# A change to a kernel

A Trainium2 kernel in raw Bass. Each change is traced through the code before it is run; then its result is given, and at the end why.

## The inputs

From the reference program:

~~~python
D_MODEL = 1024
BATCH = 1
SEQ = 512
DEPTH = 1
GRID_W = 64
CTX_LEN = 256
D_A = D_MODEL
HEAD_A = 64
H_A = D_A // HEAD_A
R_W = 64
R_A = 64
R_G = 128
SHIFT_W = 3
GN_EPS = 64e-5
D_B = D_MODEL
CHUNK = 128
G_B = 8
C_B = D_B // G_B
N_EXP = 16
CAP_FACTOR = 2
D_FF = 2 * D_MODEL
N_RWKV = 3 * D_A + 2 * R_W + 2 * R_A + R_G
N_IN = N_RWKV + 2 * D_B + 2 * D_MODEL
ALPHA = (2 * DEPTH) ** 0.25
BETA = (8 * DEPTH) ** -0.25
LN_EPS = 1e-5
_first_inputs = first_inputs
_narrow_inputs = first_inputs
DEPTH_2 = 2
N_EVEN = (DEPTH_2 + 1) // 2
N_ODD = DEPTH_2 // 2
EPS = 1e-6
DA_HEADS = 4
DA_HEAD_DIM = 64
DA_WIDTH = DA_HEADS * 2 * DA_HEAD_DIM
Q_BLOCK = 128
T5_BUCKETS = 32
T5_MAX_DIST = 128
LRU_WIDTH = D_MODEL // 2
LRU_BLOCKS = 8
LRU_BLOCK = LRU_WIDTH // LRU_BLOCKS
CONV_W = 4
CONV_PAD = (2, 1)
LRU_C = 8.0
EVEN_IN = 4 * DA_WIDTH + 2 * LRU_WIDTH
EVEN_MIX = DA_WIDTH + LRU_WIDTH
NA_HEADS = 16
NA_HEAD_DIM = 64
NA_WIDTH = NA_HEADS * NA_HEAD_DIM
NA_WIN_R = 8
NA_WIN_C = 16
def setup_inputs(seed=0):
    out = dict(first_inputs(seed))
    for name, value in second_inputs(seed + 1).items():
        if name != "x":
            out[name + "_2"] = value
    return out
def setup_inputs(seed=0):
    import zlib
    import numpy as np
    out = dict(_drawn_inputs(seed))
    spreads = {}
    factors = {'ada_b_2': 6.959,
     'norm_g_2': 8.0,
     'final_g_2': 8.519,
     't5_table_2': 8.0,
     'da_lam_2': 8.0,
     'da_subln_g_2': 8.0,
     'lru_conv_b_2': 8.0,
     'lru_w_a_2': 3.358,
     'lru_b_a_2': 47.69,
     'lru_b_x_2': 8.0,
     'na_rpb_2': 8.0}
    for name, (base, spread) in spreads.items():
        noise = np.random.default_rng([zlib.crc32(name.encode()), seed]).standard_normal(out[name].shape)
        drawn = base * np.exp(spread * noise) if base else spread * noise
        out[name] = __import__('jax').numpy.asarray(drawn.astype(out[name].dtype))
    for name, factor in factors.items():
        out[name] = (out[name] * factor).astype(out[name].dtype)
    return out
~~~

## The kernel

This version passes the check below. Parts that the changes do not touch are left out, as marked.

~~~python
from contextlib import ExitStack
import concourse.bass as bass
import numpy as np
from concourse import mybir
F32 = mybir.dt.float32
ALU = mybir.AluOpType
ACT = mybir.ActivationFunctionType
AX = mybir.AxisListType
P = 128
T, TC, D = 512, 256, 1024
TA = T + TC
KT = D // P
NX, NC_ = T // P, TC // P
NT = NX + NC_
HEAD = 64
# ... lines 16 to 19 left out
N_EXP, CAP, D_FF = 16, 64, 2048
class Steps:
    def __init__(self, eng, sem, base=0):
        self.eng, self.sem, self.base, self.n = eng, sem, base, 0
    def then(self, ins):
        self.n += 1
        return ins.then_inc(self.sem, 1)
    def settle(self):
        self.eng.wait_ge(self.sem, self.base + self.n)
    def last(self, ins):
        self.then(ins)
        self.settle()
class Core:
    def __init__(self, nc, A, stack):
        self.nc, self.A, self.stack = nc, A, stack
        self.bank = [stack.enter_context(nc.psum_tensor(f"bank{i}", [P, 512], F32)) for i in range(8)]
        self.ident = self.sb("ident", [P, P])
# ... lines 37 to 45 left out
    def hold(self, eng, name):
        eng.sem_inc(self.held[name], 1)
    def sb(self, name, shape, stack=None):
        return (stack or self.stack).enter_context(self.nc.sbuf_tensor(name, shape, F32))
    def sem(self, name):
        return self.nc.alloc_semaphore(name)
# ... lines 52 to 57 left out
def stage_constants(k):
    nc, A = k.nc, k.A
    zeroed, loaded, turned, copied = (k.sem("const_" + x) for x in "zeroed loaded turned copied".split())
# ... lines 61 to 112 left out
        self.used, self.row_moved, self.turned, self.added = (k.sem(f"{name}_{x}") for x in "used row_moved turned added".split())
# ... lines 114 to 152 left out
def stage_modulated_norm(k, hT):
    nc, A = k.nc, k.A
    RING = 4
    names = "c_in x_in pad_made c_silu sel_made stats std normed turned moved_x moved_c scaled".split()
    S = {n: k.sem("n1_" + n) for n in names}
    own_d, own_p = k.sem("n1_dve"), k.sem("n1_pool")
# ... lines 159 to 240 left out
    for dst, z, n in parts:
        own.then(dve.tensor_scalar(dst, z, w[1], None, ALU.mult))
    own.settle()
    for dst, z, n in parts:
        own.then(dve.scalar_tensor_tensor(dst[:, 1:n], z[:, 0:n - 1], w[0], dst[:, 1:n], ALU.mult, ALU.add))
    own.settle()
    for dst, z, n in parts:
# ... lines 248 to 251 left out
    loaded, mm, shift_done = (k.sem("lr_" + x) for x in "loaded mm shift_done".split())
# ... lines 253 to 296 left out
def scan_masks(k, s):
    nc = k.nc
    m = dict(
        cum=k.sb("m_cum", [P, 2, P], s),
        pair=k.sb("m_pair", [P, 2, P], s),
# ... lines 302 to 304 left out
    made = k.sem("mask_made")
# ... lines 306 to 344 left out
def stage_scan(k, hT, th, da, sg, ya, spare):
    nc, A = k.nc, k.A
    bank = k.bank
# ... lines 348 to 351 left out
    S = {n: k.sem("scan_" + n) for n in names}
    own_d, own_p = k.sem("scan_dve"), k.sem("scan_pool")
    OWN_D, OWN_P = 23, 13
    start_at_one(nc, S)
    with ExitStack() as s:
# ... lines 357 to 385 left out
        X = k.sb("X", [P, 2, 2, 2, P], s)
# ... lines 387 to 413 left out
        def _(sp):
# ... lines 415 to 429 left out
            def columns(j):
                for i in range(3):
                    load(wj[:, :, i, :], w_rkv[:, :, i, j, :], "w_loaded")
# ... lines 433 to 449 left out
        def _(pe):
# ... lines 451 to 526 left out
            half = [slice(0, HEAD), slice(HEAD, P)]
# ... lines 528 to 571 left out
            def project(j, piece):
                b, i, lo, n, o = GEMMS[piece // 2]
                if piece == 0:
                    pe.wait_ge(S["w_loaded"], 1 + (j + 1) * 48)
                    pe.wait_ge(S["sig_done"], 1 + j * 3 + 3)
                    pe.wait_ge(S["a_done"], 1 + j * 3 + 3)
                for c in range(4 * (piece % 2), 4 * (piece % 2) + 4):
                    last = mm(bank[b][:, o:o + n], wj[:, c, i, :], hT[:, c, lo:lo + n], start=(c == 0), stop=(c == KT - 1))
                if piece % 2:
                    last.then_inc(S["gemm"], 1)
# ... lines 582 to 785 left out
        def _(pool):
            tt = pool.tensor_tensor
# ... lines 788 to 814 left out
        def _(dve):
            tt, stt, ts = dve.tensor_tensor, dve.scalar_tensor_tensor, dve.tensor_scalar
# ... lines 817 to 841 left out
            with dve.Fori(0, KT) as j:
# ... lines 843 to 898 left out
                def mask(n, l):
# ... lines 900 to 931 left out
                        dve.tensor_copy(pm[:, i, 0, :], bank[4 + i][:, 0:P]).then_inc(S["p_done"], 1)
# ... lines 933 to 955 left out
def stage_merge(k, hT, ya, x1):
    nc, A = k.nc, k.A
    bank = k.bank
    RING = 3
# ... lines 960 to 974 left out
    S = {n: k.sem("mg_" + n) for n in names}
    w_loaded = [k.sem(f"mg_w{i}") for i in range(RING)]
    own_d = k.sem("mg_dve")
    with ExitStack() as s, nc.Block() as block:
# ... lines 979 to 1066 left out
        def _(act):
            for i, (kind, n, _) in enumerate(outs):
# ... lines 1069 to 1071 left out
                if kind == "v":
                    dst, fn = v[:, n % NX, n // NX * 512:n // NX * 512 + 512], ACT.Gelu
                elif kind == "u":
                    dst, fn = u[:, n, :], ACT.Gelu
                else:
                    dst, fn = gates[:, n, :], ACT.Sigmoid
# ... lines 1078 to 1142 left out
def norm_rows(dve, own, x, st, mv, rs, stats, std, n_std, center=True):
# ... lines 1144 to 1151 left out
EX_RING = 6
EX_CHUNKS = 4 * (D_FF // 512) + 2 * (D_FF // 512)
# ... lines 1154 to 1162 left out
def stage_route(k, x1, xn, aff, rank, sc2, ring, w_in):
    nc, A, bank = k.nc, k.A, k.bank
    names = "w_in stats std normed turned moved logits shifted e_done aff_done a_turned a_moved stored spread lt_made".split()
    S = {n: k.sem("rt_" + n) for n in names}
    own_d, own_p = k.sem("rt_dve"), k.sem("rt_pool")
    affinity = nc.dram_tensor("affinity_dram", [N_EXP, T], F32).ap()
    with ExitStack() as s, nc.Block() as block:
        w = k.sb("router_w", [P, KT, N_EXP], s)
        hT = k.sb("h2T", [P, KT, T], s)
# ... lines 1172 to 1175 left out
        top = k.sb("rt_top", [P, NX], s)
        total = k.sb("rt_total", [P, NX], s)
# ... lines 1178 to 1197 left out
        def _(act):
            act.wait_ge(S["stats"], NX + 1)
            act.activation(rs[:], mv[:, :, 1], ACT.Sqrt, bias=eps[:, 0:1]).then_inc(S["std"], 1)
            for j in range(0, KT, 2):
                act.wait_ge(S["turned"], j + 1)
                act.activation(hT[:, j, :], bank[j % 4][:], ACT.Identity, scale=sc2[:, j:j + 1],
                               bias=k.mod[:, 3 * KT + j, 0:1]).then_inc(S["moved"], 1)
# ... lines 1205 to 1213 left out
        def _(pe):
            for j in range(KT):
                if j >= 4:
                    pe.wait_ge(S["moved" if j % 2 == 0 else "normed"], (j // 2 - 1) if j % 2 == 0 else NX + j // 2 - 1)
# ... lines 1218 to 1221 left out
                last.then_inc(S["turned"], 1)
            pe.wait_ge(S["w_in"], 16)
            pe.wait_ge(S["moved"], KT // 2)
# ... lines 1225 to 1229 left out
            last.then_inc(S["logits"], 1)
# ... lines 1231 to 1236 left out
        def _(dve):
# ... lines 1238 to 1244 left out
            for j in range(1, KT, 2):
                dve.wait_ge(S["turned"], j + 1)
                dve.tensor_scalar(hT[:, j, :], bank[j % 4][:], sc2[:, j:j + 1], k.mod[:, 3 * KT + j, 0:1],
                                  ALU.mult, ALU.add).then_inc(S["normed"], 1)
            dve.wait_ge(S["logits"], 1)
            logits = bank[4][:, 0:NX * N_EXP].rearrange("p (n e) -> p n e", n=NX)
# ... lines 1251 to 1253 left out
            dve.wait_ge(S["e_done"], NX)
# ... lines 1255 to 1277 left out
def stage_experts(k, x1, xn, aff, rank, sc2, ring, w_in):
    nc, A, bank = k.nc, k.A, k.bank
    PAIRS, RING, CHUNKS, NF = N_EXP // 2, EX_RING, EX_CHUNKS, D_FF // 512
# ... lines 1281 to 1283 left out
    S = {n: k.sem("ex_" + n) for n in names}
    used = k.sem("ex_used")
    silu_done = k.sem("ex_silu_done")
    own_d = k.sem("ex_dve")
# ... lines 1288 to 1290 left out
    with ExitStack() as s, nc.Block() as block:
# ... lines 1292 to 1311 left out
        def _(sp):
# ... lines 1313 to 1325 left out
            sp.wait_ge(used, PAIRS * CHUNKS)
# ... lines 1327 to 1409 left out
        def _(act):
            with act.Fori(0, PAIRS) as q:
                for half in range(2):
                    act.wait_ge(S["gathered"], 1 + q * 2 + half + 1)
# ... lines 1414 to 1418 left out
                for f in range(NF):
                    act.wait_ge(used, q * CHUNKS + 4 * f + 2)
                    act.wait_ge(S["hid_made"], 1 + (q * NF + f - 1 if f else q * NF))
                    act.activation(sil[:, f % 2, :], bank[f % 2][:], ACT.Silu).then_inc(silu_done, 1)
                    if f:
                        act.wait_ge(S["hid_turned"], 1 + q * NF + f)
                        act.activation(hidT[:, 4 * f - 4:4 * f, :].rearrange("p a c -> p (a c)"), bank[4][:],
                                       ACT.Copy).then_inc(S["hidT_made"], 1)
                act.wait_ge(S["hid_turned"], 1 + q * NF + NF)
                act.activation(hidT[:, 4 * NF - 4:4 * NF, :].rearrange("p a c -> p (a c)"), bank[4][:],
                               ACT.Copy).then_inc(S["hidT_made"], 1)
                act.wait_ge(used, q * CHUNKS + CHUNKS)
                for h in range(2):
                    act.activation(y[:, 512 * h:512 * h + 512], bank[5 + h][:], ACT.Copy).then_inc(S["y_moved"], 1)
            act.wait_ge(S["stats"], 1 + NX + 1)
            act.activation(rs[:], mv[:, :, 1], ACT.Sqrt, bias=eps[:, 0:1]).then_inc(S["std"], 1)
        @block.vector
        def _(dve):
# ... lines 1437 to 1474 left out
            dve.wait_ge(S["added"], 1 + 8 * PAIRS)
# ... lines 1476 to 1492 left out
DA_HEADS, LRU_C, LAM_INIT = 4, 8.0, 0.8 - 0.6
# ... lines 1494 to 1499 left out
def stage_rms_mod(k, x, hT, layer):
    nc, bank = k.nc, k.bank
    base = 48 + 24 * layer
    S = {n: k.sem(f"rms{layer}_" + n) for n in "eps_made square std normed turned moved_d moved_a gain_made".split()}
    own_d = k.sem(f"rms{layer}_dve")
    with ExitStack() as s, nc.Block() as block:
# ... lines 1506 to 1510 left out
        def _(act):
            for n in range(NX):
                act.activation(xn[:, n, :], x[:, n, :], ACT.Square, accum_out=ss[:, n:n + 1]).then_inc(S["square"], 1)
            act.wait_ge(S["square"], NX)
            act.wait_ge(S["eps_made"], 1)
            act.activation(ss[:], ss[:], ACT.Sqrt, scale=1.0 / D, bias=eps[:, 0:1]).then_inc(S["std"], 1)
            act.wait_ge(S["gain_made"], 1)
            for j in range(0, KT, 2):
                act.wait_ge(S["turned"], j + 1)
                act.activation(hT[:, j, :], bank[j % 4][:], ACT.Identity, scale=gain[:, j:j + 1],
                               bias=k.mod[:, base + j, 2:3]).then_inc(S["moved_a"], 1)
        @block.tensor
        def _(pe):
            for j in range(KT):
# ... lines 1525 to 1530 left out
                last.then_inc(S["turned"], 1)
        @block.vector
        def _(dve):
# ... lines 1534 to 1542 left out
            for j in range(1, KT, 2):
                dve.wait_ge(S["turned"], j + 1)
                dve.tensor_scalar(hT[:, j, :], bank[j % 4][:], gain[:, j:j + 1], k.mod[:, base + j, 2:3],
                                  ALU.mult, ALU.add).then_inc(S["moved_d"], 1)
def stage_project_out(k, mixT, x, w_out, layer):
    nc, bank = k.nc, k.bank
    base = 48 + 24 * layer + 2 * KT
    S = {n: k.sem(f"po{layer}_" + n) for n in "w0_in w1_in diag_made row_mm row_moved made gated".split()}
    own_d = k.sem(f"po{layer}_dve")
    with ExitStack() as s, nc.Block() as block:
# ... lines 1553 to 1577 left out
        def _(dve):
            own = Steps(dve, own_d)
            for j in range(KT):
                dve.tensor_scalar(diag[:, j, :], k.ident[:], k.mod[:, base + j, 2:3], None, ALU.mult).then_inc(S["diag_made"], 1)
# ... lines 1582 to 1592 left out
def stage_even_mixer(k, hT, mixT):
    nc, A, bank = k.nc, k.A, k.bank
# ... lines 1595 to 1597 left out
    S = {n: k.sem("ev_" + n) for n in names}
    w_loaded = [k.sem(f"ev_w{i}") for i in range(6)]
    own_d, own_p = k.sem("ev_dve"), k.sem("ev_pool")
    OWN_D, OWN_P = 27, 3
# ... lines 1602 to 1606 left out
    with ExitStack() as s, nc.Block() as block:
# ... lines 1608 to 1610 left out
        bias = k.sb("t5_bias", [P, DA_HEADS, 7 * P], s)
# ... lines 1612 to 1624 left out
        kk = k.sb("ev_k", [P, T], s)
# ... lines 1626 to 1635 left out
        top = k.sb("ev_top", [P, 2, 2], s)
        total = k.sb("ev_total", [P, 2, 2], s)
# ... lines 1638 to 1644 left out
        def _(sp):
# ... lines 1646 to 1650 left out
            sp.dma_start(skew[:], bass.AP(bias_rows, 0, [[1, P], [2 * T, DA_HEADS], [1, 7 * P]])).then_inc(S["bias_in"], 16)
            sp.wait_ge(S["bd_zeroed"], 1 + 1)
            with sp.Fori(0, 4) as j:
                sp.wait_ge(S["proj"], 1 + j * 6)
# ... lines 1655 to 1694 left out
        def _(pe):
            mm = pe.matmul
            with pe.Fori(0, 4) as j:
                pe.wait_ge(S["gates_done"], 1 + j * 4)
                pe.wait_ge(S["scored"], 1 + j * 8)
                for i, c in enumerate((4, 5, 0, 1, 2, 3)):
# ... lines 1701 to 1708 left out
                    last.then_inc(S["proj"], 1)
# ... lines 1710 to 1716 left out
                def score(n):
                    if n == 0:
                        pe.wait_ge(S["qkv_moved"], 1 + j * 3 + 3)
                        pe.wait_ge(S["ga_moved"], 1 + j + 1)
                    else:
                        pe.wait_ge(S["scored"], 1 + j * 8 + 2 * max(n - 1, 0))
                    for m in range(2):
                        h = slice(HEAD * m, HEAD * m + HEAD)
                        mm(bank[2 + 2 * (n % 2) + m][:], q[h, n * P:n * P + P], kk[h, :], start=True, stop=True).then_inc(S["logits"], 1)
                def turn(n):
                    pe.wait_ge(S["attn_done"], 1 + j * 4 + n + 1)
                    if n == 0:
                        pe.wait_ge(S["gates_done"], 1 + j * 4 + 4)
                    else:
                        pe.wait_ge(S["attnT_moved"], 1 + j * 4 + n)
                    for c in range(NX):
                        last = pe.transpose(bank[6][:, c * P:c * P + P], attn[:, n % 2, c * P:c * P + P], k.ident[:])
                    last.then_inc(S["attn_turned"], 1)
                def values(n):
                    pe.wait_ge(S["attnT_moved"], 1 + j * 4 + n + 1)
                    for c in range(NX):
                        last = mm(bank[7][:, n * P:n * P + P], attnT[:, n % 2, c * P:c * P + P], v[:, c, :],
                                  start=(c == 0), stop=(c == NX - 1))
                    last.then_inc(S["pv"], 1)
# ... lines 1741 to 1752 left out
        def _(act):
            f = act.activation
            act.wait_ge(S["prep"], 1 + 1)
            f(lam2[:], lam2[:], ACT.Exp).then_inc(S["small_in"], 1)
            act.wait_ge(S["prep"], 1 + 2)
            f(sp_t[:, 1, :], sp_t[:, 0, :], ACT.Exp, scale=-1.0).then_inc(S["small_in"], 1)
            act.wait_ge(S["prep"], 1 + 3)
            f(sp_t[:, 3, :], sp_t[:, 2, :], ACT.Ln).then_inc(S["small_in"], 1)
            with act.Fori(0, 4) as j:
                act.wait_ge(S["proj"], 1 + j * 6 + 1)
                act.wait_ge(S["conv_done"], 1 + j)
                f(xp[:, 2:2 + T], bank[0][:], ACT.Copy).then_inc(S["xb_moved"], 1)
                act.wait_ge(S["proj"], 1 + j * 6 + 2)
                act.wait_ge(S["b_mixed"], 1 + j)
                f(gb[:], bank[1][:], ACT.Silu).then_inc(S["gb_moved"], 1)
                act.wait_ge(S["proj"], 1 + j * 6 + 6)
                act.wait_ge(S["a_mixed"], 1 + j)
                f(ga[:], bank[5][:], ACT.Silu).then_inc(S["ga_moved"], 1)
                act.wait_ge(S["u_done"], 1 + j)
                act.wait_ge(S["b_mixed"], 1 + j)
                for g, b in enumerate((0, 1, 6, 7)):
                    act.wait_ge(S["gate_mm"], 1 + j * 4 + g + 1)
                    f(gate[:, g, :], bank[b][:], ACT.Sigmoid, bias=cols[:, 5 + g:6 + g]).then_inc(S["gates_done"], 1)
                act.wait_ge(S["gates_done"], 1 + j * 4 + 4)
                for d in range(2):
                    f(a[:, d, :], gate[:, d, :], ACT.Exp, scale=cols[:, 9 + d:10 + d]).then_inc(S["a_done"], 1)
                for d in range(2):
                    f(th[:, d, :], gate[:, d, :], ACT.Tanh, scale=cposj[:, d:d + 1]).then_inc(S["tanh_done"], 1)
                def moved(n):
                    act.wait_ge(S["attn_turned"], 1 + j * 4 + n + 1)
                    act.wait_ge(S["pv"], 1 + j * 4 + max(n - 1, 0))
                    f(attnT[:, n % 2, :], bank[6][:], ACT.Copy).then_inc(S["attnT_moved"], 1)
                for n in range(NX):
                    act.wait_ge(S["top_done"], 1 + j * 4 + n + 1)
                    for m in range(2):
                        f(l[:, n % 2, m, :], l[:, n % 2, m, :], ACT.Exp, bias=top[:, n % 2, m:m + 1],
                          accum_out=total[:, n % 2, m:m + 1]).then_inc(S["e_done"], 1)
# ... lines 1790 to 1793 left out
                f(th[:], th[:], ACT.Sqrt, bias=tiny[:, 0:1]).then_inc(S["root_done"], 1)
                act.wait_ge(S["o_done"], 1 + j * 4)
                act.wait_ge(S["pv"], 1 + j * 4 + 4)
                for n in range(NX):
                    if n:
                        act.wait_ge(S["square"], 1 + j * 4 + n)
                    f(junk[:], bank[7][:, n * P:n * P + P], ACT.Square, accum_out=ss[:, n:n + 1]).then_inc(S["square"], 1)
                act.wait_ge(S["square"], 1 + j * 4 + 4)
                f(ss[:], ss[:], ACT.Sqrt, scale=1.0 / P, bias=eps[:, 0:1]).then_inc(S["std"], 1)
        @block.vector
        def _(dve):
            tt, stt, ts = dve.tensor_tensor, dve.scalar_tensor_tensor, dve.tensor_scalar
# ... lines 1806 to 1811 left out
            dve.tensor_reduce(lam2[:], lam4[:, 0:2, :], AX.X, ALU.add).then_inc(S["prep"], 1)
# ... lines 1813 to 1823 left out
            own.last(tt(sp_t[:, 3, :], sp_t[:, 3, :], sp_t[:, 0, :], ALU.add))
            own.last(ts(sp_t[:, 0, :], lam, -1.0, 0.0, ALU.mult, ALU.max))
            own.last(tt(sp_t[:, 3, :], sp_t[:, 3, :], sp_t[:, 0, :], ALU.add))
            own.then(ts(cneg[:, 0, :], sp_t[:, 3, :], -LRU_C, None, ALU.mult))
            own.then(ts(cneg[:, 1, :], sp_t[:, 3, :], LRU_C, None, ALU.mult))
            own.then(tt(neglam[:], lam2[:, 1:2], lam2[:, 0:1], ALU.subtract))
            own.settle()
            own.last(ts(neglam[:], neglam[:], LAM_INIT, None, ALU.subtract))
            dve.wait_ge(S["bias_in"], 1 + 16)
            for h in range(DA_HEADS):
                own.then(dve.tensor_copy(bias[:, h, :], skew[:, h, ::-1]))
            start = own.n
            with dve.Fori(0, 4) as j:
                own = Steps(dve, own_d, j * OWN_D + start)
# ... lines 1838 to 1844 left out
                dve.wait_ge(S["xb_moved"], 1 + j + 1)
                dve.wait_ge(S["u_done"], 1 + j)
                own.last(ts(xc[:], xp[:, 0:T], cols[:, 0:1], cols[:, 4:5], ALU.mult, ALU.add))
                own.last(stt(xc[:], xp[:, 1:1 + T], cols[:, 1:2], xc[:], ALU.mult, ALU.add))
                own.last(stt(xc[:], xp[:, 2:2 + T], cols[:, 2:3], xc[:], ALU.mult, ALU.add))
                stt(xc[:], xp[:, 3:3 + T], cols[:, 3:4], xc[:], ALU.mult, ALU.add).then_inc(S["conv_done"], 1)
                for i, dst in enumerate((q[:], kk[:], v[:].rearrange("p n c -> p (n c)"))):
                    dve.wait_ge(S["proj"], 1 + j * 6 + 3 + i)
                    dve.tensor_copy(dst, bank[2 + i][:]).then_inc(S["qkv_moved"], 1)
                def score(n):
                    view = bias[:, j, T - P - n * P:2 * T - P - n * P]
                    for m in range(2):
                        dve.wait_ge(S["logits"], 1 + j * 8 + 2 * n + m + 1)
                        stt(l[:, n % 2, m, :], bank[2 + 2 * (n % 2) + m][:], HEAD ** -0.5, view,
                            ALU.mult, ALU.add).then_inc(S["scored"], 1)
                    dve.wait_ge(S["scored"], 1 + j * 8 + 2 * n + 2)
                    own.last(dve.tensor_reduce(top[:, n % 2, :], l[:, n % 2], AX.X, ALU.max))
                    ts(top[:, n % 2, :], top[:, n % 2, :], -1.0, None, ALU.mult).then_inc(S["top_done"], 1)
                def weigh(n):
                    t = total[:, n % 2, :]
                    dve.wait_ge(S["e_done"], 1 + j * 8 + 2 * n + 2)
                    own.last(dve.reciprocal(t, t))
                    own.then(tt(t[:, 1:2], t[:, 1:2], neglam[:], ALU.mult))
                    if n >= 2:
                        dve.wait_ge(S["attn_turned"], 1 + j * 4 + n - 1)
                    own.last(ts(attn[:, n % 2, :], l[:, n % 2, 0, :], t[:, 0:1], None, ALU.mult))
                    stt(attn[:, n % 2, :], l[:, n % 2, 1, :], t[:, 1:2], attn[:, n % 2, :], ALU.mult, ALU.add).then_inc(S["attn_done"], 1)
                score(0)
                for n in range(NX):
                    if n + 1 < NX:
                        score(n + 1)
                    weigh(n)
                dve.wait_ge(S["std"], 1 + j + 1)
                dve.wait_ge(S["o_turned"], 1 + j)
                own.last(dve.reciprocal(ss[:], ss[:]))
                for n in range(NX):
                    ts(o[:, n, :], bank[7][:, n * P:n * P + P], ss[:, n:n + 1], None, ALU.mult).then_inc(S["o_done"], 1)
                dve.wait_ge(S["u_done"], 1 + j + 1)
                own.then(dve.tensor_tensor_scan(gate[:, 0, :], a[:, 0, :], u[:, 0, :], 0.0, ALU.mult, ALU.add))
                own.last(dve.tensor_tensor_scan(gate[:, 1, ::-1], a[:, 1, ::-1], u[:, 1, ::-1], 0.0, ALU.mult, ALU.add))
                own.last(tt(gate[:, 0, :], gate[:, 0, :], gate[:, 1, :], ALU.add))
                tt(mixT[:, DA_HEADS + j, :], gate[:, 0, :], gb[:], ALU.mult).then_inc(S["b_mixed"], 1)
                dve.wait_ge(S["o_turned"], 1 + j + 1)
                stt(mixT[:, j, :], bank[6][:], subln[:, 0:1], ga[:], ALU.mult, ALU.mult).then_inc(S["a_mixed"], 1)
                assert own.n == OWN_D, own.n
NA_HEADS, ROWS, COLS, WIN = 16, T // HEAD, HEAD, 16
def stage_odd_mixer(k, hT, mixT):
    nc, A, bank = k.nc, k.A, k.bank
    PAIRS, M = NA_HEADS // 2, 2 * ROWS - 2
    names = """rpb_in zeroed table_made table_stored mask_made bias_in bias_masked proj qk_moved v_moved g_moved
        logits scored top_done e_done p_done turned pT_moved pv mixed""".split()
    S = {n: k.sem("na_" + n) for n in names}
    w_loaded = [k.sem(f"na_w{i}") for i in range(4)]
    own_d, own_p = k.sem("na_dve"), k.sem("na_pool")
    OWN_D = 16
    DR, DC = 2 * ROWS - 1, 2 * WIN - 1
    table_dram = nc.dram_tensor("na_table_dram", [NA_HEADS, DR, 2 * COLS], F32)
    skewed = [bass.AP(table_dram, r * 2 * COLS, [[DR * 2 * COLS, NA_HEADS], [1, COLS], [2 * COLS, M], [1, COLS]]) for r in range(2)]
    w_in = A["odd_w_in_2"][0].rearrange("(i p) (s n c) -> n s p i c", p=P, s=4, n=PAIRS)
    start_at_one(nc, S)
    with ExitStack() as s, nc.Block() as block:
# ... lines 1906 to 1917 stand in the diff
        pT = k.sb("na_pT", [P, 2, 2, T], s)
        @block.sync
        def _(sp):
            sp.dma_start(rpb[:], A["na_rpb_2"][0].rearrange("h r c -> h (r c)")).then_inc(S["rpb_in"], 16)
# ... lines 1922 to 1935 stand in the diff
            pool.memset(table[:], 0.0).then_inc(S["zeroed"], 1)
            own.last(pool.memset(mask[:], 0.0))
            for r in range(2):
                rows = slice(HEAD * r, HEAD * r + HEAD)
                lo, hi = mask[rows, WIN:COLS], mask[rows, 0:COLS - WIN]
                own.last(pool.affine_select(out=lo, in_=lo, compare_op=ALU.is_ge, fill=NEVER, base=COLS - 1 - WIN + WIN // 2,
                                            pattern=[[-1, COLS - WIN]], channel_multiplier=-1))
# ... lines 1943 to 2025 stand in the diff
            dve.wait_ge(S["rpb_in"], 1 + 16)
# ... lines 2027 to 2070 stand in the diff
    own_d = k.sem("fin_dve")
    with ExitStack() as s, nc.Block() as block:
        gain = k.sb("final_gain", [P, D], s)
        sq = k.sb("fin_sq", [P, NX, D], s)
        ss = k.sb("fin_ss", [P, NX], s)
        eps = k.sb("fin_eps", [P, 1], s)
        @block.sync
        def _(sp):
            sp.dma_start(gain[:], A["final_g_2"].partition_broadcast(P)).then_inc(S["g_in"], 16)
            for n in range(NX):
                sp.wait_ge(S["done"], n + 1)
                sp.dma_start(out[0, n * P:n * P + P, :], x[:, n, :]).then_inc(S["stored"], 16)
            sp.wait_ge(S["stored"], 16 * NX)
        @block.scalar
        def _(act):
            for n in range(NX):
                act.activation(sq[:, n, :], x[:, n, :], ACT.Square, accum_out=ss[:, n:n + 1]).then_inc(S["square"], 1)
            act.wait_ge(S["square"], NX)
            act.wait_ge(S["eps_made"], 1)
            act.activation(ss[:], ss[:], ACT.Sqrt, scale=1.0 / D, bias=eps[:, 0:1]).then_inc(S["std"], 1)
        @block.vector
        def _(dve):
            own = Steps(dve, own_d)
            dve.memset(eps[:], RMS_EPS).then_inc(S["eps_made"], 1)
            dve.wait_ge(S["std"], 1)
            own.last(dve.reciprocal(ss[:], ss[:]))
            dve.wait_ge(S["g_in"], 16)
            for n in range(NX):
                dve.scalar_tensor_tensor(x[:, n, :], x[:, n, :], ss[:, n:n + 1], gain[:], ALU.mult, ALU.mult).then_inc(S["done"], 1)
def two_block_program(nc, A, out):
    with ExitStack() as stack:
        k = Core(nc, A, stack)
        x = k.sb("x1", [P, NX, D])
        stage_constants(k)
        with nc.cleanup_on_exit(), ExitStack() as mixer:
            hT = k.sb("hT", [P, KT, TA], mixer)
            ya = k.sb("ya", [P, KT, T], mixer)
            stage_modulated_norm(k, hT)
            with ExitStack() as scan:
                th = k.sb("th", [HEAD, 2, TA], scan)
                da = k.sb("da", [HEAD, 2, TA], scan)
                sg = k.sb("sg", [P, T], scan)
                stage_low_rank(k, hT, th, da, sg)
                stage_scan(k, hT, th, da, sg, ya, x)
            stage_merge(k, hT, ya, x)
        with nc.cleanup_on_exit(), ExitStack() as moe:
# ... lines 2117 to 2124 left out
        hT = k.sb("h2T_mixer", [P, KT, T])
        mixT = k.sb("mixT", [P, KT, T])
        stage_rms_mod(k, x, hT, 0)
        stage_even_mixer(k, hT, mixT)
        stage_project_out(k, mixT, x, A["even_w_out_2"][0], 0)
        stage_rms_mod(k, x, hT, 1)
        stage_odd_mixer(k, hT, mixT)
        stage_project_out(k, mixT, x, A["odd_w_out_2"][0], 1)
# ... lines 2133 to 2148 left out
~~~

## The check

Each version is built for the chip and then run in the instruction-level simulator with its race detector on. The run must end, and the outputs must be finite and agree with the reference within bounds. A version can fail by a data race, a semaphore race, a deadlock, NaN or inf, wrong values, a read of memory that it has not written, or a refusal by the build. The simulator fills memory that was never written with NaN and refuses most reads of bytes that still belong to an earlier tile.

## Change 1, to the kernel above

~~~diff
--- before.py
+++ after.py
@@ -1906,12 +1906,12 @@
         rpb = k.sb("rpb", [NA_HEADS, DR * DC], s)
         table = k.sb("na_table", [NA_HEADS, DR, 2 * COLS], s)
         mask = k.sb("na_mask", [P, COLS], s)
-        bias = k.sb("na_bias", [P, 2, M, COLS], s)
+        bias = k.sb("na_bias", [P, 2, 2, M, COLS], s)
         w = k.sb("na_w", [P, 4, KT, P], s)
-        q = k.sb("na_q", [P, T], s)
-        kk = k.sb("na_k", [P, T], s)
-        v = k.sb("na_v", [P, NX, P], s)
-        g = k.sb("na_g", [P, T], s)
+        q = k.sb("na_q", [P, 2, T], s)
+        kk = k.sb("na_k", [P, 2, T], s)
+        v = k.sb("na_v", [P, 2, NX, P], s)
+        g = k.sb("na_g", [P, 2, T], s)
         l = k.sb("na_l", [P, 2, 2, T], s)
         top = k.sb("na_top", [P, 2, 2], s)
         total = k.sb("na_total", [P, 2, 2], s)
@@ -1922,14 +1922,26 @@
             sp.wait_ge(S["table_made"], 1 + 1)
             sp.dma_start(table_dram.ap(), table[:]).then_inc(S["table_stored"], 16)
             sp.wait_ge(S["table_stored"], 1 + 16)
-            with sp.Fori(0, PAIRS) as j:
+            def columns(j, turn):
                 for i in range(4):
-                    sp.wait_ge(S["proj"], 1 + j * 4)
+                    if i == 0:
+                        sp.wait_ge(S["proj"], 1 + turn * 4)
                     sp.dma_start(w[:, i], w_in[j, i]).then_inc(w_loaded[i], 16)
-                sp.wait_ge(S["scored"], 1 + j * 8)
+            def biases(j, p):
+                if not isinstance(j, int) or j:
+                    sp.wait_ge(S["scored"], 1 + (j - 1) * 8)
                 for h in range(2):
                     for r in range(2):
-                        sp.dma_start(bias[HEAD * r:HEAD * r + HEAD, h], skewed[r][j * 2 + h]).then_inc(S["bias_in"], 16)
+                        sp.dma_start(bias[HEAD * r:HEAD * r + HEAD, p, h], skewed[r][j * 2 + h]).then_inc(S["bias_in"], 16)
+            columns(0, 0)
+            biases(0, 0)
+            with sp.Fori(0, PAIRS // 2 - 1) as i:
+                for p in (1, 0):
+                    columns(i * 2 + 2 - p, i * 2 + 2 - p)
+                    biases(i * 2 + 2 - p, p)
+            columns(PAIRS - 1, PAIRS - 1)
+            biases(PAIRS - 1, 1)
+            columns(0, PAIRS)
         @block.gpsimd
         def _(pool):
             own = Steps(pool, own_p)
@@ -1943,83 +1955,108 @@
                 own.last(pool.affine_select(out=hi, in_=hi, compare_op=ALU.is_ge, fill=NEVER, base=WIN // 2 - 1 - (COLS - 1),
                                             pattern=[[1, COLS - WIN]], channel_multiplier=1))
             pool.sem_inc(S["mask_made"], 1)
-            with pool.Fori(0, PAIRS) as j:
-                pool.wait_ge(S["bias_in"], 1 + j * 64 + 64)
-                pool.tensor_tensor(bias[:].rearrange("p h m c -> p (h m) c"), bias[:].rearrange("p h m c -> p (h m) c"),
-                                   mask[:].unsqueeze(1).to_broadcast([P, 2 * M, COLS]), ALU.add).then_inc(S["bias_masked"], 1)
+            with pool.Fori(0, PAIRS // 2) as i:
+                for p in range(2):
+                    pool.wait_ge(S["bias_in"], 1 + (i * 2 + p) * 64 + 64)
+                    pair = bias[:, p].rearrange("p h m c -> p (h m) c")
+                    pool.tensor_tensor(pair, pair, mask[:].unsqueeze(1).to_broadcast([P, 2 * M, COLS]), ALU.add)\
+                        .then_inc(S["bias_masked"], 1)
         @block.tensor
         def _(pe):
             mm = pe.matmul
-            with pe.Fori(0, PAIRS) as j:
-                pe.wait_ge(S["scored"], 1 + j * 8)
-                for i in range(4):
+            def project(j, i, half):
+                o = bank[2 + i % 2]
+                if half == 0:
                     pe.wait_ge(w_loaded[i], j * 16 + 16)
-                    for t in range(KT):
-                        if i == 2:
-                            for n in range(NX):
-                                last = mm(bank[i][:, n * P:n * P + P], hT[:, t, n * P:n * P + P], w[:, i, t, :],
-                                          start=(t == 0 and n == 0), stop=(t == KT - 1), skip_group_check=True)
-                        else:
-                            last = mm(bank[i][:], w[:, i, t, :], hT[:, t, :], start=(t == 0), stop=(t == KT - 1))
+                    if i < 2:
+                        pe.wait_ge(S["v_moved" if i == 0 else "g_moved"], 1 + j)
+                    else:
+                        pe.wait_ge(S["qk_moved"], 1 + j * 2 + i - 1)
+                for t in range(4 * half, 4 * half + 4):
+                    if i == 2:
+                        for n in range(NX):
+                            last = mm(o[:, n * P:n * P + P], hT[:, t, n * P:n * P + P], w[:, i, t, :],
+                                      start=(t == 0 and n == 0), stop=(t == KT - 1), skip_group_check=True)
+                    else:
+                        last = mm(o[:], w[:, i, t, :], hT[:, t, :], start=(t == 0), stop=(t == KT - 1))
+                if half:
                     last.then_inc(S["proj"], 1)
-                def score(n):
-                    if n == 0:
-                        pe.wait_ge(S["qk_moved"], 1 + j * 2 + 2)
-                    elif n == 1:
-                        pe.wait_ge(S["g_moved"], 1 + j + 1)
-                        pe.wait_ge(S["v_moved"], 1 + j + 1)
-                    else:
-                        pe.wait_ge(S["scored"], 1 + j * 8 + 2 * n - 2)
+            def score(j, p, n):
+                if n == 0:
+                    pe.wait_ge(S["qk_moved"], 1 + j * 2 + 2)
+                pe.wait_ge(S["scored"], 1 + j * 8 + 2 * n)
+                for h in range(2):
+                    c = slice(HEAD * h, HEAD * h + HEAD)
+                    mm(bank[h][:], q[c, p, n * P:n * P + P], kk[c, p, :], start=True, stop=True).then_inc(S["logits"], 1)
+            def turn(j, n):
+                for h in range(2):
+                    pe.wait_ge(S["p_done"], 1 + j * 8 + 2 * n + h + 1)
+                    pe.wait_ge(S["pT_moved"], 1 + j * 8 + 2 * max(n - 1, 0) + (h + 1 if n else 0))
+                    for c in range(NX):
+                        last = pe.transpose(bank[4 + h][:, c * P:c * P + P], l[:, n % 2, h, c * P:c * P + P], k.ident[:])
+                    last.then_inc(S["turned"], 1)
+            def values(j, p, n):
+                pe.wait_ge(S["pT_moved"], 1 + j * 8 + 2 * n + 2)
+                pe.wait_ge(S["mixed"], 1 + j * 4 + max(n - 1, 0))
+                pe.wait_ge(S["v_moved"], 1 + j + 1)
+                k.hold(pe, "pe")
+                for c in range(NX):
                     for h in range(2):
-                        c = slice(HEAD * h, HEAD * h + HEAD)
-                        mm(bank[2 * (n % 2) + h][:], q[c, n * P:n * P + P], kk[c, :], start=True, stop=True).then_inc(S["logits"], 1)
-                def turn(n):
-                    for h in range(2):
-                        pe.wait_ge(S["p_done"], 1 + j * 8 + 2 * n + h + 1)
-                        pe.wait_ge(S["pT_moved"], 1 + (j * 8 + 2 * max(n - 1, 0) + (h + 1 if n else 0)))
-                        for c in range(NX):
-                            last = pe.transpose(bank[4 + h][:, c * P:c * P + P], l[:, n % 2, h, c * P:c * P + P], k.ident[:])
-                        last.then_inc(S["turned"], 1)
-                def values(n):
-                    pe.wait_ge(S["pT_moved"], 1 + j * 8 + 2 * n + 2)
-                    pe.wait_ge(S["mixed"], 1 + j * 4 + max(n - 1, 0))
-                    pe.wait_ge(S["v_moved"], 1 + j + 1)
-                    for c in range(NX):
-                        for h in range(2):
-                            e = slice(HEAD * h, HEAD * h + HEAD)
-                            last = mm(bank[6 + n % 2][e, 0:P], v[:, c, e], pT[:, n % 2, h, c * P:c * P + P],
-                                      start=(c == 0), stop=(c == NX - 1), skip_group_check=True)
-                    last.then_inc(S["pv"], 1)
-                score(0)
-                score(1)
-                for n in range(NX):
-                    turn(n)
-                    if n + 2 < NX:
-                        score(n + 2)
-                    values(n)
+                        e = slice(HEAD * h, HEAD * h + HEAD)
+                        last = mm(bank[6 + n % 2][e, 0:P], v[:, p, c, e], pT[:, n % 2, h, c * P:c * P + P],
+                                  start=(c == 0), stop=(c == NX - 1), skip_group_check=True)
+                last.then_inc(S["pv"], 1)
+            for i in range(4):
+                for half in range(2):
+                    project(0, i, half)
+            with pe.Fori(0, PAIRS // 2) as i:
+                for p in range(2):
+                    j = i * 2 + p
+                    score(j, p, 0)
+                    for n in range(NX):
+                        project(j + 1, n, 0)
+                        if n:
+                            values(j, p, n - 1)
+                        project(j + 1, n, 1)
+                        if n + 1 < NX:
+                            score(j, p, n + 1)
+                        turn(j, n)
+                    values(j, p, NX - 1)
         @block.scalar
         def _(act):
             f = act.activation
-            with act.Fori(0, PAIRS) as j:
+            def move_v(j, p):
                 act.wait_ge(S["proj"], 1 + j * 4 + 3)
-                act.wait_ge(S["pv"], 1 + j * 4)
-                f(v[:].rearrange("p n c -> p (n c)"), bank[2][:], ACT.Copy).then_inc(S["v_moved"], 1)
+                f(v[:, p].rearrange("p n c -> p (n c)"), bank[2][:], ACT.Copy).then_inc(S["v_moved"], 1)
+            def move_g(j, p):
                 act.wait_ge(S["proj"], 1 + j * 4 + 4)
-                act.wait_ge(S["mixed"], 1 + j * 4)
-                f(g[:], bank[3][:], ACT.Silu).then_inc(S["g_moved"], 1)
-                def moved(n):
-                    for h in range(2):
-                        act.wait_ge(S["turned"], 1 + j * 8 + 2 * n + h + 1)
-                        act.wait_ge(S["pv"], 1 + j * 4 + max(n - 1, 0))
-                        f(pT[:, n % 2, h, :], bank[4 + h][:], ACT.Copy).then_inc(S["pT_moved"], 1)
-                for n in range(NX):
-                    for h in range(2):
-                        act.wait_ge(S["top_done"], 1 + j * 8 + 2 * n + h + 1)
-                        f(l[:, n % 2, h, :], l[:, n % 2, h, :], ACT.Exp, bias=top[:, n % 2, h:h + 1],
-                          accum_out=total[:, n % 2, h:h + 1]).then_inc(S["e_done"], 1)
-                    if n:
-                        moved(n - 1)
-                moved(NX - 1)
+                f(g[:, p], bank[3][:], ACT.Silu).then_inc(S["g_moved"], 1)
+            def weigh(j, n):
+                for h in range(2):
+                    act.wait_ge(S["top_done"], 1 + j * 8 + 2 * n + h + 1)
+                    f(l[:, n % 2, h, :], l[:, n % 2, h, :], ACT.Exp, bias=top[:, n % 2, h:h + 1],
+                      accum_out=total[:, n % 2, h:h + 1]).then_inc(S["e_done"], 1)
+            def moved(j, n):
+                for h in range(2):
+                    act.wait_ge(S["turned"], 1 + j * 8 + 2 * n + h + 1)
+                    act.wait_ge(S["pv"], 1 + j * 4 + max(n - 1, 0))
+                    f(pT[:, n % 2, h, :], bank[4 + h][:], ACT.Copy).then_inc(S["pT_moved"], 1)
+            move_v(0, 0)
+            move_g(0, 0)
+            with act.Fori(0, PAIRS // 2) as i:
+                for p in range(2):
+                    j = i * 2 + p
+                    weigh(j, 0)
+                    for n in range(NX):
+                        if n == 3:
+                            act.wait_ge(S["mixed"], 1 + j * 4)
+                            move_g(j + 1, 1 - p)
+                        if n == 2:
+                            act.wait_ge(S["pv"], 1 + j * 4)
+                            move_v(j + 1, 1 - p)
+                        if n + 1 < NX:
+                            weigh(j, n + 1)
+                        moved(j, n)
         @block.vector
         def _(dve):
             tt, stt, ts = dve.tensor_tensor, dve.scalar_tensor_tensor, dve.tensor_scalar
@@ -2027,44 +2064,47 @@
             dve.wait_ge(S["zeroed"], 1 + 1)
             dve.tensor_copy(table[:, :, COLS - WIN:COLS + WIN - 1], rpb[:, ::-1].rearrange("h (r c) -> h r c", c=DC)).then_inc(S["table_made"], 1)
             dve.wait_ge(S["mask_made"], 1 + 1)
-            with dve.Fori(0, PAIRS) as j:
-                own = Steps(dve, own_d, j * OWN_D)
-                for i, dst in enumerate((q, kk)):
-                    dve.wait_ge(S["proj"], 1 + j * 4 + 1 + i)
-                    dve.wait_ge(S["logits"], 1 + j * 8)
-                    dve.tensor_copy(dst[:], bank[i][:]).then_inc(S["qk_moved"], 1)
-                dve.wait_ge(S["bias_masked"], 1 + j + 1)
-                def score(n):
-                    for h in range(2):
-                        dve.wait_ge(S["logits"], 1 + j * 8 + 2 * n + h + 1)
-                        if n >= 2:
-                            dve.wait_ge(S["turned"], 1 + j * 8 + 2 * (n - 2) + h + 1)
-                        else:
-                            dve.wait_ge(S["turned"], 1 + j * 8)
-                        flat = bias[:, h].rearrange("p m c -> p (m c)")[:, P * n:P * n + T][:, ::-1]
-                        stt(l[:, n % 2, h, :], bank[2 * (n % 2) + h][:], HEAD ** -0.5, flat, ALU.mult, ALU.add).then_inc(S["scored"], 1)
-                        dve.wait_ge(S["scored"], 1 + j * 8 + 2 * n + h + 1)
-                        own.last(dve.tensor_reduce(top[:, n % 2, h:h + 1], l[:, n % 2, h, :], AX.X, ALU.max))
-                        ts(top[:, n % 2, h:h + 1], top[:, n % 2, h:h + 1], -1.0, None, ALU.mult).then_inc(S["top_done"], 1)
-                def normal(n):
-                    for h in range(2):
-                        t = total[:, n % 2, h:h + 1]
-                        dve.wait_ge(S["e_done"], 1 + j * 8 + 2 * n + h + 1)
-                        own.last(dve.reciprocal(t, t))
-                        ts(l[:, n % 2, h, :], l[:, n % 2, h, :], t, None, ALU.mult).then_inc(S["p_done"], 1)
-                def mix(n):
-                    dve.wait_ge(S["pv"], 1 + j * 4 + n + 1)
-                    dve.wait_ge(S["g_moved"], 1 + j + 1)
-                    tt(mixT[:, j, n * P:n * P + P], bank[6 + n % 2][:, 0:P], g[:, n * P:n * P + P], ALU.mult).then_inc(S["mixed"], 1)
-                score(0)
-                for n in range(NX):
-                    if n + 1 < NX:
-                        score(n + 1)
-                    normal(n)
-                    if n:
-                        mix(n - 1)
-                mix(NX - 1)
-                assert own.n == OWN_D, own.n
+            def move_qk(j, p, i):
+                dve.wait_ge(S["proj"], 1 + j * 4 + 1 + i)
+                dve.tensor_copy((q, kk)[i][:, p], bank[2 + i][:]).then_inc(S["qk_moved"], 1)
+            def score(own, j, p, n):
+                for h in range(2):
+                    dve.wait_ge(S["logits"], 1 + j * 8 + 2 * n + h + 1)
+                    dve.wait_ge(S["turned"], 1 + j * 8 + (2 * (n - 2) + h + 1 if n >= 2 else 0))
+                    flat = bias[:, p, h].rearrange("p m c -> p (m c)")[:, P * n:P * n + T][:, ::-1]
+                    stt(l[:, n % 2, h, :], bank[h][:], HEAD ** -0.5, flat, ALU.mult, ALU.add).then_inc(S["scored"], 1)
+                    dve.wait_ge(S["scored"], 1 + j * 8 + 2 * n + h + 1)
+                    own.last(dve.tensor_reduce(top[:, n % 2, h:h + 1], l[:, n % 2, h, :], AX.X, ALU.max))
+                    ts(top[:, n % 2, h:h + 1], top[:, n % 2, h:h + 1], -1.0, None, ALU.mult).then_inc(S["top_done"], 1)
+            def normal(own, j, n):
+                for h in range(2):
+                    t = total[:, n % 2, h:h + 1]
+                    dve.wait_ge(S["e_done"], 1 + j * 8 + 2 * n + h + 1)
+                    own.last(dve.reciprocal(t, t))
+                    ts(l[:, n % 2, h, :], l[:, n % 2, h, :], t, None, ALU.mult).then_inc(S["p_done"], 1)
+            def mix(j, p, n):
+                dve.wait_ge(S["pv"], 1 + j * 4 + n + 1)
+                dve.wait_ge(S["g_moved"], 1 + j + 1)
+                tt(mixT[:, j, n * P:n * P + P], bank[6 + n % 2][:, 0:P], g[:, p, n * P:n * P + P], ALU.mult).then_inc(S["mixed"], 1)
+            for i in range(2):
+                move_qk(0, 0, i)
+            with dve.Fori(0, PAIRS // 2) as i:
+                for p in range(2):
+                    j = i * 2 + p
+                    own = Steps(dve, own_d, j * OWN_D)
+                    dve.wait_ge(S["bias_masked"], 1 + j + 1)
+                    score(own, j, p, 0)
+                    normal(own, j, 0)
+                    for n in range(NX):
+                        if n:
+                            mix(j, p, n - 1)
+                        if n < 2:
+                            move_qk(j + 1, 1 - p, n)
+                        if n + 1 < NX:
+                            score(own, j, p, n + 1)
+                            normal(own, j, n + 1)
+                    mix(j, p, NX - 1)
+                    assert own.n == OWN_D, own.n
 def stage_final(k, x, out):
     nc, A = k.nc, k.A
     S = {n: k.sem("fin_" + n) for n in "g_in eps_made square std scaled done stored".split()}
~~~

### Trace

1. Hunks in order.
 - Buffers: `bias` becomes [P,2,2,M,COLS]; `q`, `kk`, `v`, `g` get two slots.
 - SP: `columns(j, turn)` waits `proj` once and loads four `w` parts on `w_loaded[i]`; `biases(j, p)` waits `scored` and adds 64 to `bias_in`; the first and last pairs are peeled off, and an extra `columns(0, PAIRS)` follows.
 - Pool: two pairs per trip, masking `bias[:, p]`.
 - PE: `project` uses banks 2 and 3 in halves, `score` banks 0 and 1, `turn` banks 4 and 5, `values` banks 6 and 7; `k.hold(pe, "pe")` is new here.
 - ACT: `move_v`, `move_g` one pair ahead.
 - DVE: `move_qk` one pair ahead; `score`, `normal`, `mix` take a slot.

2. Space. M = 14, so `bias` grows by 2*14*64*4 = 7168 bytes and the four others by 2048 each: 15360 bytes per partition. The printed large tensors (`x1`, `h2T_mixer`, `mixT`, `na_w` at 16 KiB each, `na_bias` at 14 KiB, `na_l` and `na_pT` at 8 KiB each) stand far below the usable 208 KiB.

3. Weight reload. Does `columns(j+1)` overwrite `w` in use? It waits `proj >= 1 + (j+1)*4`, reached when all four projections of pair j have completed; each had waited `w_loaded[i] >= j*16 + 16`. Loads of two pairs on one `w_loaded[i]` are therefore never in flight together. The last, `columns(0, 8)`, waits 33 and feeds `project(8, ...)`, which waits 144 = 9*16. This is sound.

4. Bias slot reuse. At loop i=0, p=1: `biases(1, 1)` waits `scored >= 1`, already met; slot 1 is unused. At p=0: `biases(2, 0)` waits 9, so pair 0 is scored. After the loop, `biases(7, 1)` waits 49, so pairs 0 to 5 are scored, and slot 1 was last pair 5's. The bytes are safe from overwriting.

5. Bias count. Can the Pool wait `bias_in >= 1 + j*64 + 64` be met by anything but pair j's transfers? For j=0 it needs 65. SP issues `biases(0, 0)`, four DMAs. Then `columns(1, 1)` waits `proj >= 5`, and that depends on `w_loaded`, `v_moved`, `g_moved` and `qk_moved`, none of which depends on `bias_in`. Then `biases(1, 1)` passes its `scored >= 1` wait at once. Nothing requires pair 0's four DMAs to have finished before pair 1's four begin on the same semaphore.

6. Does queue order close step 5? All eight come from SP. The Trainium skill's page "DMA: Bandwidth & Descriptors" states that completion is not FIFO per issuing engine and that an intermediate count does not say which bytes landed; it names two in-flight DMAs sharing one semaphore as a way for a wait to pass early. Each load has 64 destination partitions over 16 source heads' rows by skewed pattern, on several engines, so increments of pair 1 may bring the count to 65 while a share of pair 0 is outstanding.

7. Steady state. `biases(j+1)` waits `scored >= 1 + j*8`, which covers pairs up to j-1. The bias of pair j was issued under the previous wait and is consumed only in masking and scoring pair j. The `proj >= 1 + (j+1)*4` wait is met during pair j-1's body, without pair j's bias. The overlap therefore recurs. The removed line `sp.wait_ge(S["scored"], 1 + j * 8)` before loading pair j had forced pair j-1's bias to be landed, masked and used. The suspicion stands as a semaphore race.

8. PE prologue and progress. `project(0, 0)` waits `v_moved >= 1` and `project(0, 1)` `g_moved >= 1`, both met; `project(0, 2)` and `(0, 3)` wait `qk_moved` 2 and 3, met by DVE `move_qk(0, 0, i)`. ACT takes v and g at `proj` 4 and 5. In pair 0: `score` 0, `project(1, 0)`, `score` 1, `turn(0)`. DVE does score 0, normal 0, `move_qk(1, 1, 0)` on `proj >= 6`, already issued by PE, then score 1. ACT does weigh 0, weigh 1, moved 0; then `values(0)` can run. No cycle here.

9. Later turns. At n=2 ACT `move_v(1, 1)` waits `proj >= 8`, from `project(1, 2, 1)`, before which PE needs only `values(1)` and moved 1, done by ACT at n=1. At n=3 `move_g` waits `proj >= 9`, after `values(2)`, whose moved 2 ACT did at n=2. The last trip behaves the same with the dummy pair 8. Progress holds.

10. Banks. Bank 2 carries q then v, bank 3 k then g: `project(j, 2)` waits for q's copy, `project(j+1, 0)` waits `v_moved >= 1 + j + 1`, and bank 3 mirrors this. Banks 0 and 1 wait `scored >= 1 + j*8 + 2*n`. Banks 4 and 5 wait `pT_moved`; banks 6 and 7 wait `mixed` of n-2. The halved accumulation groups stay alone in their bank, so no `start` clears another's bits.

11. Slots. `move_qk(j+1, 1-p)` overwrites q and k of pair j-1, whose logits DVE already waited for in scoring. `move_v` waits `pv >= 1 + j*4` and `move_g` `mixed >= 1 + j*4`, both covering pair j-1. `l` is guarded by `turned`, and `pT` by `pv`. `OWN_D` is 4*2*2 = 16, as asserted.

12. `k.hold` increments `held["pe"]`; the lines that make `held` are left out, so nothing is inferred from it.

13. Weighing. Reuse, banks and progress close on quoted waits. The one open place is `bias_in`: one counter for two bias slots in flight, with an intermediate wait on it. A wait that increments of different pairs can meet is a semaphore race on the first pair already. The possible stale read of `bias` by Pool follows from that same cause. A semaphore race is forecast.

Verdict before the run: it fails with a semaphore race (chance of passing: 20 in 100).

### Result

The version failed with a semaphore race.

~~~text
SemaphoreRace: SP (I-6687) increments semaphore 183:na_bias_in from 65 to 81 and is not ordered after Pool (I-6812)'s wait for it >= 65, which can be met by SP (I-6638) (incremented it to 17), SP (I-6639) (incremented it to 33), SP (I-6640) (incremented it to 49), SP (I-6641) (incremented it to 65) and also by SP (I-6639) (incremented it to 33), SP (I-6640) (incremented it to 49), SP (I-6641) (incremented it to 65) and this update: on hardware the wait may pass after either.
~~~

## Trying a fix

Step 5 found it: `biases(0, 0)` is I-6638 to I-6641, counting 17 to 65, I-6812 is Pool's wait for 65, and I-6687 is a pair 1 load. A repair must order each pair's increments after the previous pair's 64; an SP wait does.

~~~diff
--- before.py
+++ after.py
@@ -1930,4 +1930,5 @@
             def biases(j, p):
                 if not isinstance(j, int) or j:
+                    sp.wait_ge(S["bias_in"], 1 + j * 64)
                     sp.wait_ge(S["scored"], 1 + (j - 1) * 8)
                 for h in range(2):
~~~

Before pair j loads, SP waits for 1 + j*64, the full count through pair j-1. Pair j's increments then follow all that Pool's wait for pair j-1 counts, including the peeled pair 7. The awaited transfers are already issued, so no cycle arises, and both slots stay. No space is added. A second fault hidden by this one remains possible, notably around `held`, whose lines are left out; the other printed waits close. Chance of passing: 88 in 100.

The patched version passed the check.

The run confirms that one SP wait on `bias_in` removes the reported race; the patched version was not run on a chip. It cures the fault: pair j's loads start only after pair j-1's have all landed. It keeps both slots and the early loading, but gives up two pairs' bias loads in flight together. The `held` risk named in the forecast rested on left-out lines; nothing showed. The "must" before the patch was too strict: ordering pair j's loads after Pool's wait for pair j-1, or one semaphore for each slot, would also meet the rule.

## Why change 1 failed

The message carries the rule: an increment that a `>=` wait did not count, but that could meet it in place of one it counted, must be ordered after that wait, or after the increments it counted. The old kernel also had one `bias_in`; there `sp.wait_ge(S["scored"], 1 + j * 8)` gave the first order. A chip could be harmed: Pool could mask bytes that have not landed, and the late load would overwrite the masked values (not run).

The trace in hindsight. The forecast was right. Steps 5 to 7 decided it, with the right wait value 65 and the right lost guard.

Step 1, "`score`, `normal`, `mix` take a slot": false for `normal`, which is `normal(own, j, n)` and takes no `p`.

Step 6, "over 16 source heads' rows": false. `skewed[r][j * 2 + h]` selects one head, so each load moves 64 × 14 × 64 elements of one head.

Step 9, "needs only `values(1)` and moved 1": false. `project(j + 1, 2, 0)` also waits `w_loaded[2]` and `qk_moved` 4, and `score` 2 and `turn(1)` stand before it on PE; SP, DVE and ACT meet these, so progress still holds on paper.

Step 10, "stay alone in their bank": false for i == 2. Four column groups share bank 2, and only `start=(t == 0 and n == 0)` starts.

In the simulator, the patched version's pass shows no fault in progress or banks.

To carry over. When a load is moved a slot ahead, check whether its DMA semaphore still counts only one slot in flight: a wait for an intermediate total does not say which load landed, so give each slot its own semaphore, make the issuer wait for the earlier load's full count first, or order the later load after the consumer's wait, as the old kernel did.
